# A change to a kernel

A Trainium2 kernel in raw Bass. Each change is traced through the code before it is run; then its result is given, and at the end why.

## The inputs

From the reference program:

~~~python
D_MODEL = 1024
BATCH = 1
SEQ = 512
DEPTH = 2
CHUNK = 64
Q_BLOCK = 128
N_MIXERS = 2
N_A = (DEPTH + 1) // 2
N_B = DEPTH // 2
MLA_HEADS = 8
MLA_NOPE = 128
MLA_ROPE = 64
MLA_V = 128
MLA_Q_RANK = 384
MLA_KV_RANK = 256
MLA_IN = MLA_Q_RANK + MLA_KV_RANK + MLA_ROPE
ROPE_THETA = 10000.0
DIFF_HEADS = 8
DIFF_HEAD_DIM = 64
DIFF_V = 2 * DIFF_HEAD_DIM
DIFF_IN = 3 * DIFF_HEADS * 2 * DIFF_HEAD_DIM
D_FF = -(-8 * D_MODEL // (3 * 256)) * 256
ALPHA = (2 * DEPTH) ** 0.25
BETA = (8 * DEPTH) ** -0.25
LN_EPS = 1e-5
RMS_EPS = 1e-6
NEG_BIG = -1e30
N_EVEN = (DEPTH + 1) // 2
N_ODD = DEPTH // 2
D_A = D_MODEL // 2
A_CONV = 3
D_B = D_MODEL // 2
POOL_WINDOWS = (2, 4, 8, 16)
POOL_GROUPS = len(POOL_WINDOWS)
POOL_GC = D_B // POOL_GROUPS
EV_IN = 3 * D_A + D_B
EV_MIX = D_A + D_B
D_C = D_MODEL // 2
HEAD_DIM = 64
H_C = D_C // HEAD_DIM
D_D = D_MODEL // 2
D_CONV = 31
OD_IN = 3 * D_C + H_C + 2 * D_D
OD_MIX = D_C + D_D
D_FF_2 = int(math.ceil((8 * D_MODEL / 3) / 256) * 256)
def setup_inputs(seed=0):
    out = dict(first_inputs(seed))
    for name, value in second_inputs(seed + 1).items():
        if name != "x":
            out[name + "_2"] = value
    return out
def setup_inputs(seed=0):
    import zlib
    import numpy as np
    out = dict(_drawn_inputs(seed))
    spreads = {}
    factors = {'mla_g_q': 8.0,
     'mla_g_kv': 8.0,
     'diff_lam_k1': 8.0,
     'diff_lam_q2': 8.0,
     'diff_g_sub': 23.6,
     'od_forget_b_2': 39.016,
     'od_dw_b_2': 8.0,
     'od_cn_g_2': 6.058,
     'od_cn_b_2': 8.0,
     'ev_pool_scale_2': 3.378}
    for name, (base, spread) in spreads.items():
        noise = np.random.default_rng([zlib.crc32(name.encode()), seed]).standard_normal(out[name].shape)
        drawn = base * np.exp(spread * noise) if base else spread * noise
        out[name] = __import__('jax').numpy.asarray(drawn.astype(out[name].dtype))
    for name, factor in factors.items():
        out[name] = (out[name] * factor).astype(out[name].dtype)
    return out
~~~

## The kernel

This version passes the check below. Parts that the changes do not touch are left out, as marked.

~~~python
import itertools
import math
from contextlib import ExitStack
import concourse.bass as bass
import numpy as np
from concourse import mybir
F32 = mybir.dt.float32
F32R = mybir.dt.float32r
ALU = mybir.AluOpType
ACT = mybir.ActivationFunctionType
P = 128
S = 512
NB = S // P
D = 1024
KD = D // P
D_FF = 2816
CHUNK = 8
# ... lines 18 to 21 left out
RING = 6144
# ... lines 23 to 96 left out
        off = PLACED.get((name, i))
# ... lines 98 to 105 left out
    for u, (name, i, size, off, over) in enumerate(UNITS):
# ... lines 107 to 121 left out
    name, i, size, off, over = UNITS[u]
# ... lines 123 to 140 left out
STEPS = [(t, k) for t in range(3) for k in range(KD)]
LATE_V = {2: 4, 4: 5, 6: 6, 7: 7}
def head_slots(h):
    if h == 6:
        steps, ends = STEPS, (0, 4, 6, 10, 12, 16, 18, 24, 24)
    else:
        steps, ends = STEPS[KD:] + STEPS[4 * (h % 2):4 * (h % 2) + 4], (0, 3, 5, 8, 10, 13, 15, 20, 20)
    return [steps[a:b] for a, b in zip(ends, ends[1:])]
# ... lines 149 to 151 left out
MLA_K = (2, 2, 2, 2, 3, 3, 3)
MLA_STEPS = [(t, k) for t in range(7) for k in range(MLA_K[t])]
MLA_SLOTS = (MLA_STEPS[0:3], MLA_STEPS[3:5], MLA_STEPS[5:8], MLA_STEPS[8:9], MLA_STEPS[9:12], MLA_STEPS[12:13], MLA_STEPS[13:17], [])
def finished(slot, depth):
    return [t for t, k in slot if k == depth[t] - 1]
# ... lines 157 to 159 left out
    def at(self, d=0):
        return self.n + d
    def add(self, k=1):
        self.n += k
def build(nc, x, xT, par, con, rcon, gb, w, out):
    ctx = ExitStack()
    with ctx:
        def sb(name, shape, dt=F32, stack=ctx):
            return stack.enter_context(nc.sbuf_tensor(name, shape, dt))
        def sem(name):
            return ctx.enter_context(nc.semaphore(name))
        parm = sb("parm", [P, NPAR])
        ones = sb("ones", [P, P])
        inverse = sb("inverse", [P, len(COUNTS)])
        neg_half = sb("neg_half", [P, NB])
# ... lines 175 to 180 stand in the diff
        moment = sb("moment", [P, NB, 2])
        tvar = sb("tvar", [P, NB])
        troot = sb("troot", [P, NB])
        sb("pad0", [P, PADDING[0]])
        raw = sb("raw", [P, RING])
        whi = sb("whi", [P, RING], F32R)
# ... lines 187 to 193 stand in the diff
        fPT1 = sb("fPT1", [P, NB, S], F32, idle)
        idle.close()
        idle = ExitStack()
        TD = [sb(f"TD{i}", [P, 32, 32], F32, idle) for i in range(len(BLOCKED))]
        idle.close()
        idle = ExitStack()
        mPT1 = sb("mPT1", [P, NB, S], F32, idle)
        idle.close()
        idle = ExitStack()
        dVS = sb("dVS", [P, NB, S], F32, idle)
        idle.close()
# ... lines 205 to 207 left out
        idle = ExitStack()
        BS = sb("BS", [P, 2048], F32, idle)
        idle.close()
# ... lines 211 to 230 left out
        idle = ExitStack()
        HH = sb("HH", [P, REST, S], F32R, idle)
        HL = sb("HL", [P, REST, S], F32R, idle)
        idle.close()
        silt = sb("silt", [P, NB, 2 * P], F32, ph)
        hft = sb("hft", [P, NB, 2 * P], F32, ph)
        HF = [sb(f"HF{c}", [P, CHUNK, S], F32, ph) for c in range(2)]
# ... lines 238 to 258 left out
        CH = sb("CH", [P, 5, S], F32R, ph)
# ... lines 260 to 267 left out
        mQN = [[sb(f"mQN{i}{m}", [P, S], F32, ph) for m in range(2)] for i in range(2)]
        mKN = [[sb(f"mKN{i}{m}", [P, S], F32, ph) for m in range(2)] for i in range(2)]
        mQR = [sb(f"mQR{i}", [P, S], F32, ph) for i in range(2)]
        mV = [[sb(f"mV{i}{m}", [P, NB, P], F32, ph) for m in range(2)] for i in range(2)]
# ... lines 272 to 290 left out
        idle = ExitStack()
        ect = sb("ect", [P, NB, 2 * P], F32, idle)
        ezt = sb("ezt", [P, NB, 2 * P], F32, idle)
        idle.close()
# ... lines 295 to 305 left out
        idle = ExitStack()
# ... lines 307 to 309 left out
        idle = ExitStack()
# ... lines 311 to 320 left out
        idle = ExitStack()
        fBD0 = sb("fBD0", [P, S], F32, idle)
        idle.close()
# ... lines 324 to 334 left out
        bank = [ctx.enter_context(nc.psum_tensor(f"bank{i}", [P, S], F32)) for i in range(8)]
# ... lines 336 to 343 left out
        tile_done = sem("tile_done")
        tile_free = sem("tile_free")
# ... lines 346 to 355 left out
        va_free = sem("va_free")
# ... lines 357 to 374 left out
        xn_ready = sem("xn_ready")
# ... lines 376 to 420 left out
        def _(sp):
            chunk = 3 * P
            for k in range(KD):
                sp.dma_start(raw[:, k * chunk:(k + 1) * chunk], w["mla_in"][0, :, k * chunk:(k + 1) * chunk])\
                  .then_inc(first_in[k], 16)
                sp.dma_start(xs[:, k, :], xT[k]).then_inc(first_in[k], 16)
            sp.dma_start(raw[:, 3072:6144], w["mla_in"][1]).then_inc(raw_ready[1], 16)
            sp.dma_start(parm[:], par).then_inc(par_in, 16)
            sp.dma_start(cons[:], con).then_inc(par_in, 16)
            sp.dma_start(rtab[:], rcon).then_inc(par_in, 16)
            def load(u):
                name, i, size, off, overlaps = UNITS[u]
                plain, sums = raw_free(u)
                sp.wait_ge(lo_ready, plain)
                if sums:
                    sp.wait_ge(bsum_ready, sums)
                sp.dma_start(raw[:, off:off + size], w[name][i, :, 0:size]).then_inc(raw_ready[u % SEMS], 16)
            def load_norm(norm):
                sp.wait_ge(*((xn_ready, 8 * norm) if norm else (va_free, 16)))
                if norm == 2:
                    sp.wait_ge(va_free, 25)
                if norm == 6:
                    sp.wait_ge(va_free, 44)
                sp.dma_start(GB[:], gb[norm]).then_inc(gb_in, 16)
            norms = Count()
            for u in range(2, len(UNITS)):
                load(u)
                if u == FIRST_UNIT["mla_o"] + 2:
                    sp.wait_ge(w_used, FIRST_UNIT["mla_o"])
                    for t in range(NB):
                        sp.dma_start(X[:, t, :], x[t]).then_inc(x_in, 16)
# ... lines 452 to 454 left out
            for t in range(NB):
                for d in range(2):
                    sp.wait_ge(xn_ready, 8 * 7 + 2 * t + d + 1)
                    sp.dma_start(out[t, :, d * HALF:(d + 1) * HALF], X[:, t, d * HALF:(d + 1) * HALF]).then_inc(stored, 16)
            sp.wait_ge(stored, 16 * 2 * NB)
        @block.scalar
        def _(act):
            unit, tiles, srcs, auxf, gates, small = (Count() for _ in range(6))
            def split_w(n=1):
                for _ in range(n):
# ... lines 465 to 469 left out
                    act.copy(whi[:, off:off + size], raw[:, off:off + size]).then_inc(hi_ready, 1)
                    unit.add()
            def split_block(q):
# ... lines 473 to 475 left out
                if q % 7 in SUMS:
                    act.wait_ge(bsum_ready, sums_to(q))
                    act.copy(whi[:, off:off + size], BS[:]).then_inc(bsum_hi, 1)
                else:
                    act.wait_ge(raw_ready[unit.n % SEMS], 16 * (unit.n // SEMS + (1 if unit.n % SEMS else 0)))
                    act.copy(whi[:, off:off + size], raw[:, off:off + size]).then_inc(bsum_hi, 1)
                unit.add()
            def split_x(dst, src):
                act.wait_ge(src_ready, srcs.at(1))
                act.copy(dst, src).then_inc(act_hi, 1)
                srcs.add()
            def split_at(dst, src, sem_, value):
                act.wait_ge(sem_, value)
                act.copy(dst, src).then_inc(act_hi, 1)
# ... lines 490 to 506 left out
            def ffn(last=False):
                split_w(2)
                for t in range(NB):
                    act.wait_ge(tile_done, tiles.at(t + 1))
# ... lines 511 to 513 left out
                for n in range(2, FFN_UNITS - 1):
# ... lines 515 to 519 left out
                    elif n + 2 < FFN_UNITS or not last:
# ... lines 521 to 523 left out
                    if n < DOWN_AT and FFN_ORDER[n][0] == "gu":
                        j, i = FFN_ORDER[n][1], gates.n % 2
                        act.wait_ge(tile_done, tiles.at(1))
                        if gates.n >= 2:
                            act.wait_ge(tile_free, tiles.at(-2))
# ... lines 529 to 533 left out
                        if j >= 2 * CHUNK:
                            act.wait_ge(tile_free, tiles.at())
# ... lines 536 to 544 left out
            for k in range(KD):
                act.wait_ge(first_in[k], 32)
                act.copy(whi[:, k * chunk:(k + 1) * chunk], raw[:, k * chunk:(k + 1) * chunk])\
# ... lines 548 to 554 left out
            for j, b, t in LATENT_TILES:
                act.wait_ge(tile_done, t)
                act.activation(CH[:, j, :], bank[b][:], ACT.Copy, scale=pcol("g_c", j)).then_inc(act_hi, 1)
# ... lines 558 to 565 left out
            rows_, trx, vax, recx, probs = (Count() for _ in range(5))
# ... lines 567 to 583 left out
            act.activation(qscale[:], root[:], ACT.Copy, scale=-MLA_SCALE).then_inc(qscale_ready, 1)
            for m in range(2):
                act.wait_ge(tile_done, tiles.at(6 + m))
                act.wait_ge(tile_free, tiles.at(5 + m))
                act.copy(mQN[0][m][:], bank[(3, 0)[m]][:]).then_inc(tile_free, 1)
            tiles.add(7)
            def mla_high(p):
                for m in range(2):
                    vax.add()
                    act.wait_ge(va_done, vax.at())
                    act.copy(XH[:, 2 * p + m, :], bank[6 + m][:]).then_inc(oh_ready, 1)
            for s in range(17):
                p, qb = divmod(s, 4)
                if s < 16:
                    for m in range(2):
                        c = 2 * (s % 2) + m
                        exp_row(mL[s % 2][m][:, 0:(qb + 1) * P], negmax[:, c:c + 1], rowsum[:, c:c + 1])
                    sums_inverted()
# ... lines 602 to 609 stand in the diff
                    keep_p(mPT[m], 6 + m, (s - 1) % 4)
                if qb == 1 and p < 3 or s in (12, 13):
                    split_w()
                if p < 3 and qb == 3:
# ... lines 614 to 624 left out
            def high_head(h):
                vax.add()
                act.wait_ge(va_done, vax.at())
# ... lines 628 to 632 left out
            for s in range(33):
                h, j = divmod(s, 4)
                if s < 32:
# ... lines 636 to 640 left out
                    if j == 0 and h in LATE_V or j == 1 and h:
                        vax.add()
# ... lines 643 to 655 left out
            vax.add()
# ... lines 657 to 662 left out
            for t in range(NB):
                act.wait_ge(tile_done, tiles.at(t + 1))
# ... lines 665 to 670 left out
            for j in range(4):
                split_at(EPH[:, j, :], EY[:, 4 + j, :], tile_free, tiles.at(j + 1))
# ... lines 673 to 675 left out
            for j in range(4):
                split_at(EAH[:, j, :], EY[:, j, :], tile_free, tiles.at(j - 3))
# ... lines 678 to 689 left out
            def sigmoid(i):
                act.wait_ge(tile_done, tiles.at(2))
                act.wait_ge(tile_free, tiles.at())
# ... lines 693 to 696 left out
            for t in range(NB):
                act.wait_ge(tile_done, tiles.at(t + 1))
# ... lines 699 to 711 left out
            act.wait_ge(tile_free, tiles.at())
# ... lines 713 to 745 left out
            act.wait_ge(tile_free, tiles.at())
# ... lines 747 to 753 left out
            def odd_high(k):
                vax.add()
                act.wait_ge(va_done, vax.at())
                act.copy((fYH if k < 2 else XH)[:, k, :], bank[6][:]).then_inc(oh_ready, 1)
            for s in range(17):
                p, qb = divmod(s, 4)
                if s < 16:
# ... lines 761 to 768 left out
                    if qb == 0:
                        vax.add()
# ... lines 771 to 782 left out
                if s == 6:
                    act.wait_ge(cn_ready, 1)
                    for t in range(NB):
                        act.activation(fz[t][:, 0:S], fz[t][:, 0:S], ACT.Identity, bias=st[:, 3 * NB + t:3 * NB + t + 1],
                                       scale=root[:, t:t + 1]).then_inc(rows_scaled, 1)
# ... lines 788 to 795 left out
                if s == 12:
                    act.wait_ge(tile_free, tiles.at())
# ... lines 798 to 809 left out
        def _(pool):
            unit, his, whis = Count(), Count(), Count()
            def split_w(n=1):
                for _ in range(n):
                    name, i, size, off, overlaps = UNITS[unit.n]
                    pool.wait_ge(hi_ready, whis.at(1))
                    pool.tensor_tensor(wlo[:, off:off + size], raw[:, off:off + size],
                                       whi[:, off:off + size].bitcast(F32), ALU.subtract).then_inc(lo_ready, 1)
# ... lines 818 to 821 left out
                pool.memset(relay[:], 0.0).then_inc(lo_ready, 1)
                unit.add()
            def split_x(dst, src, hi):
                pool.wait_ge(act_hi, his.at(1))
# ... lines 826 to 832 stand in the diff
            def layer_norm():
                for t in range(NB):
                    norms.add()
                    pool.wait_ge(tvar_ready, norms.at())
# ... lines 837 to 841 left out
            def ffn(last=False):
                pool.wait_ge(xn_ready, 2 * norms.n)
                split_w(3)
                for n in range(2, FFN_UNITS - 1):
# ... lines 846 to 851 left out
                    elif n + 2 < FFN_UNITS or not last:
# ... lines 853 to 862 left out
            for k in range(KD):
                part = slice(k * chunk, (k + 1) * chunk)
# ... lines 865 to 868 left out
                pool.tensor_tensor(wlo[:, part], raw[:, part], whi[:, part].bitcast(F32), ALU.subtract)\
                    .then_inc(first_lo if k < KD - 1 else lo_ready, 1)
            unit.add()
            whis.add()
            relay_split()
            def add_squares(j, k, ready):
# ... lines 875 to 881 stand in the diff
            add_squares(0, 2, 5).then_inc(squares_summed, 1)
            inverse_root()
            his.add(5)
            split_w(8)
# ... lines 886 to 888 left out
            pool.wait_ge(xn_ready, 2 * norms.n)
            split_w(3)
            for h in range(9):
                if h < 8:
                    split_w()
                if h:
                    inverse_root()
# ... lines 896 to 901 left out
            pool.wait_ge(xn_ready, 2 * norms.n)
# ... lines 903 to 915 left out
            pool.wait_ge(xn_ready, 2 * norms.n)
            def tap_weights(i):
                pool.tensor_tensor(TD[i][:], stack.unsqueeze(1).to_broadcast([P, 32, 32]),
                                   pcol_block("taps", i).unsqueeze(2).to_broadcast([P, 32, 32]), ALU.mult).then_inc(td_ready, 1)
# ... lines 920 to 932 left out
            inverse_root()
# ... lines 934 to 945 left out
        def _(pe):
# ... lines 947 to 959 left out
            def release(ins):
                if used_up[0]:
                    ins.then_inc(w_used, used_up[0])
                    used_up[0] = 0
            def claim(b):
                if b in freed:
                    pe.wait_ge(*freed[b])
            def tile_end(ins, b):
                ins.then_inc(tile_done, 1)
                tiles.add()
                freed[b] = (tile_free, tiles.n)
            def product(out, off, xh, xl, start, stop):
                release(pe.matmul(out, whi[:, off:off + P], xh, start=start, stop=False))
                pe.matmul(out, whi[:, off:off + P], xl, start=False, stop=False)
                return pe.matmul(out, wlo[:, off:off + P], xh, start=False, stop=stop)
            def tile(b, offs, xh=XH, xl=XL):
                claim(b)
                for k, off in enumerate(offs):
                    ins = product(bank[b][:], off, xh[:, k, :], xl[:, k, :], k == 0, k == len(offs) - 1)
                tile_end(ins, b)
# ... lines 980 to 983 left out
            def opening(nt, ks=range(KD)):
# ... lines 985 to 987 left out
                for k in ks:
                    if k % 4 == 0:
                        pe.wait_ge(xh_ready, norms.at(k // 4 - 1))
                    for which in (whi, wlo):
                        for t in range(nt):
                            if k == 0 and which is whi:
                                claim(t)
# ... lines 995 to 1006 left out
            def token_product(b, t, off, xh, xl, start, stop):
                rows = slice(t * P, (t + 1) * P)
# ... lines 1009 to 1047 left out
            def v_transposes(b, src, ready):
                pe.wait_ge(tile_free, ready)
                claim(b)
                for i in range(NB):
                    ins = pe.transpose(bank[b][:, i * P:(i + 1) * P], src[:, i * P:(i + 1) * P], ident)
                value_end(ins, b)
# ... lines 1054 to 1057 left out
            def last_units(units, source, depth, b0, pair, values=False):
# ... lines 1059 to 1075 left out
                for t in range(NB):
                    for i, ks in enumerate(units[-2:]):
                        if t == 0 and i == 1:
                            offs.append(begin_unit(0))
                        if ks[0] == 0:
                            claim(b0 + t)
# ... lines 1082 to 1088 left out
                elif values:
# ... lines 1090 to 1092 left out
            def out_part(offs, sets, source, t, i):
                if i == 0:
                    claim(4 + t)
# ... lines 1096 to 1114 left out
            def early_units(b0=4, behind=1):
                def part(t, i, off):
                    rows, out, ks = slice(t * P, (t + 1) * P), bank[b0 + t][:], range(4 * i, 4 * i + 4)
                    pe.wait_ge(xh_ready, norms.at(2 * t + i + 1))
                    if i == 0:
                        claim(b0 + t)
                    for k in ks:
                        cols = slice(off + k % 4 * HALF, off + k % 4 * HALF + HALF)
                        release(pe.matmul(out, XH[:, k, rows], whi[:, cols], start=k == 0, stop=False))
                        pe.matmul(out, XH[:, k, rows], wlo[:, cols], start=False, stop=False)
                    pe.wait_ge(xl_ready, norms.at(2 * t + i + 1))
                    for k in ks:
                        cols = slice(off + k % 4 * HALF, off + k % 4 * HALF + HALF)
                        ins = pe.matmul(out, XL[:, k, rows], whi[:, cols], start=False, stop=k == KD - 1)
                    if i:
                        tile_end(ins, b0 + t)
# ... lines 1131 to 1142 left out
            def early_transposes():
                pe.wait_ge(tile_free, tiles.at(-2))
                for e in range(2):
                    claim(4 + e)
# ... lines 1147 to 1152 left out
            def token_transposes(t):
                if norms.n == 14 * NB:
                    return
                for d in range(2):
                    b = tb0[0] + (2 * t + d) % 4
                    pe.wait_ge(xn_ready, norms.at(2 * t + d + 1))
                    claim(b)
# ... lines 1160 to 1180 left out
            def spread(b, src):
                for q in range(NB):
                    ins = pe.matmul(bank[b][:, q * P:(q + 1) * P], src[:, q:q + 1].to_broadcast([P, P]), ident,
                                    start=True, stop=True)
                ins.then_inc(norm_out, 1)
# ... lines 1186 to 1192 stand in the diff
            def strassen(q):
                off, i = begin_unit(), q % 2
                pe.wait_ge(asum_lo, q + 1)
                for r in range(2):
                    b, rows = 4 + 2 * i + r, slice(r * P, (r + 1) * P)
                    claim(b)
                    for k in range(4):
                        cols = slice(off + k * HALF, off + (k + 1) * HALF)
                        release(pe.matmul(bank[b][:], AH[i][:, k, rows], whi[:, cols], start=k == 0, stop=False))
                        pe.matmul(bank[b][:], AL[i][:, k, rows], whi[:, cols], start=False, stop=False)
                        ins = pe.matmul(bank[b][:], AH[i][:, k, rows], wlo[:, cols], start=False, stop=k == 3)
# ... lines 1204 to 1226 left out
            def transposes(dst_bank, src, n, ready, value):
                pe.wait_ge(ready, value)
                claim(dst_bank)
# ... lines 1230 to 1232 left out
            def steps(off, slot, depth, offset, xh, xl, banks, xbase=None):
                for t, k in slot:
                    if k == 0:
                        claim(banks[t])
                    kx = k + (xbase[t] if xbase else 0)
                    ins = product(bank[banks[t]][:], off + offset(t, k), xh[:, kx, :], xl[:, kx, :], k == 0, k == depth[t] - 1)
                    if k == depth[t] - 1:
                        tile_end(ins, banks[t])
            def value_product(A, v, rows, cols, behind):
                pe.wait_ge(aux_free, aux.at(-behind))
                claim(7)
                for kb in range(NB):
                    ins = pe.matmul(bank[7][rows, kb * P:S], v[:, kb, cols], A["PT"][:, kb, kb * P:S],
# ... lines 1246 to 1249 left out
            for t in range(3):
                pe.matmul(bank[t][:], whi[:, t * P:(t + 1) * P], XH[:, 0, :], start=True, stop=False)
                pe.matmul(bank[t][:], whi[:, t * P:(t + 1) * P], XL[:, 0, :], start=False, stop=False)
            pe.wait_ge(first_lo, 1)
            for t in range(3):
                pe.matmul(bank[t][:], wlo[:, t * P:(t + 1) * P], XH[:, 0, :], start=False, stop=False)
            for k in range(1, KD):
# ... lines 1257 to 1261 left out
                for t in range(3):
                    ins = product(bank[t][:], (k * 3 + t) * P, XH[:, k, :], XL[:, k, :], k == 0, k == KD - 1)
                    if k == KD - 1:
                        tile_end(ins, t)
# ... lines 1266 to 1270 left out
            for t in range(3):
                tile((3, 0, 1)[t], [off + (k * 3 + t) * P for k in range(KD)])
                if t == 0:
                    mean_squares(5, 3, KVR, 1)
                if t == 1:
# ... lines 1276 to 1283 stand in the diff
            mean_squares(5, 0, QR, 3)
            mla_steps(off, MLA_STEPS[5:8])
            for k in range(3):
                pe.wait_ge(tile_free, 4 + k)
                mla_steps(off, MLA_STEPS[8 + k:9 + k])
            mla_steps(off, MLA_STEPS[11:])
            out_ready = {}
            def mla_attend(p):
                for m in range(2):
                    pe.wait_ge(tr_free, trs.at(m - 1))
                    claim(6 + m)
                    value_end(attend(6 + m, slice(0, P), mV[p % 2][m], slice(0, P), mPT[m]), 6 + m)
                    out_ready[2 * p + m] = (va_free, vas.n)
            def mla_out(k):
                out_k(off, k % 4, *attended(k), out_ready[k], k == 0, k == KD - 1)
# ... lines 1299 to 1307 stand in the diff
                if s == 14:
                    off = begin_unit()
                for m in range(2):
                    claim(4 + m)
                    pe.matmul(bank[4 + m][:, 0:n], mQN[i][m][:, qb * P:n], mKN[i][m][:, 0:n], start=True, stop=False)
                if qb == 0:
                    pe.wait_ge(rope_ready, p + 2)
# ... lines 1315 to 1323 stand in the diff
                    mla_steps(off, MLA_SLOTS[2 * qb])
                else:
                    mla_out((0, 2, 4, 5)[qb])
                for m in range(2) if s else ():
# ... lines 1328 to 1330 left out
                elif qb < 2:
# ... lines 1332 to 1342 left out
            def pair_steps(off, slot):
                steps(off, slot, (KD,) * 3, pair_offset, XH, XL, (0, 1, 2))
            def head_steps(off, h, i):
                def offset(t, k):
                    return (k * 2 + t - 1) * P if t else (2 * KD + (k if h == 6 else k % 4)) * P
                steps(off, DIFF_SLOTS[h][i], (KD,) * 3, offset, XH, XL, (0, 1, 2))
            def head_transposes(h):
                pe.wait_ge(va_free, vas.n)
                claim(7)
# ... lines 1352 to 1354 left out
                out_ready[h] = (va_free, vas.n)
            out_ready = {}
            def diff_attend(h):
                pe.wait_ge(tr_free, trs.n)
                claim(7)
                v, cols = (dVS, slice(h * P, (h + 1) * P)) if h < 4 else (dV[h % 2], slice(0, P))
                for t in range(NB):
                    rows = slice(t * P, (t + 1) * P)
                    for kb in range(t + 1):
                        ins = pe.matmul(bank[7][:, rows], dPT[:, kb, rows], v[:, kb, cols], start=kb == 0, stop=kb == t)
# ... lines 1365 to 1370 left out
            for s in range(32):
                h, j = divmod(s, 4)
                i, n = h % 2, (j + 1) * P
                if j == 0:
                    pe.wait_ge(tile_free, tiles.at(-1 if h in (2, 4, 6) else 0))
# ... lines 1376 to 1380 left out
                claim(4)
                claim(5)
                for m in range(2):
                    half = slice(64 * m, 64 * m + 64)
# ... lines 1385 to 1392 left out
                if j == 0 and h in LATE_V:
                    v_transposes(7, dVT, dvt_ready)
# ... lines 1395 to 1400 left out
                elif j < 2:
# ... lines 1402 to 1427 left out
            pe.wait_ge(tile_free, tiles.at(-1))
            for e in range(2):
                claim(4 + e)
# ... lines 1431 to 1495 left out
            for k in range(KD):
                if k == 3:
                    pe.wait_ge(tile_free, gated)
# ... lines 1499 to 1516 left out
            for s in range(16):
# ... lines 1518 to 1522 left out
                if qb == 0:
                    pe.wait_ge(tile_free, tiles.at())
# ... lines 1525 to 1566 left out
        def _(dve):
            tiles, aux, los, steps, exps, gates, outs, roots, smalls, accs, norms, lgs, vas, recs, ohs = (Count() for _ in range(15))
            earlies = Count()
            def link(ins):
                ins.then_inc(step, 1)
                steps.add()
                dve.wait_ge(step, steps.at())
            def take(op, n=1):
                dve.wait_ge(tile_done, tiles.at(n))
                op().then_inc(tile_free, n)
# ... lines 1577 to 1611 left out
            def token_norm(b0, tbanks, scale):
# ... lines 1613 to 1616 left out
                for t in range(NB):
# ... lines 1618 to 1626 left out
                    for d in range(2):
                        dve.scalar_tensor_tensor(xhalf(t, d), xhalf(t, d), moment[:, t, 0:1], GB[:, d * HALF:(d + 1) * HALF],
                                                 ALU.subtract, ALU.mult).then_inc(step, 1)
                        steps.add()
                    dve.wait_ge(troot_ready, 4 * norms.n + t + 1)
                    for d in range(2):
                        dve.wait_ge(step, steps.at(d - 1))
                        dve.scalar_tensor_tensor(xhalf(t, d), xhalf(t, d), troot[:, t:t + 1], GB[:, D + d * HALF:D + (d + 1) * HALF],
                                                 ALU.mult, ALU.add).then_inc(xn_ready, 1)
# ... lines 1636 to 1653 left out
            def low_block(q):
# ... lines 1655 to 1657 left out
                dve.tensor_tensor(wlo[:, off:off + 2048], src, whi[:, off:off + 2048].bitcast(F32), ALU.subtract).then_inc(bsum_lo, 1)
            def left_sum(q):
                first, second, sign = PRODUCTS[q % 7][0:3]
                c = q // 7 % 2
                if sign:
                    if q:
                        dve.wait_ge(asum_lo, 7 * ((q - 1) // 7) + max(i for i in LEFT_SUMS if i <= (q - 1) % 7) + 1)
                    dve.wait_ge(tile_free, tiles.at())
# ... lines 1666 to 1685 left out
            def ffn():
                for t in range(NB):
                    dve.wait_ge(gate_done, gates.at(t + 1))
                    take(lambda: dve.tensor_tensor(hft[:, t, :], silt[:, t, :], bank[4 + t][:, 2 * P:4 * P], ALU.mult))
                gates.add(NB)
                for n in range(2, DOWN_AT + 1):
# ... lines 1692 to 1701 left out
                    if n < DOWN_AT and FFN_ORDER[n][0] == "gu":
                        j = FFN_ORDER[n][1]
                        dst = HF[j // CHUNK][:, j % CHUNK, :] if j < 2 * CHUNK else sil[j % 2][:]
                        dve.wait_ge(gate_done, gates.at(1))
                        take(lambda: dve.tensor_tensor(dst, sil[j % 2][:], bank[2 * (j % 2) + 1][:], ALU.mult), 2)
# ... lines 1707 to 1711 left out
            def take_value(op):
                dve.wait_ge(va_done, vas.at(1))
                op().then_inc(va_free, 1)
                vas.add()
            def low_value(k, b):
                ohs.add()
                dve.wait_ge(oh_ready, ohs.at())
                take_value(lambda: dve.tensor_tensor(XL[:, k, :], bank[b][:], XH[:, k, :].bitcast(F32), ALU.subtract))
# ... lines 1720 to 1736 left out
            def normalise(A, i, qb, col):
# ... lines 1738 to 1742 left out
                dve.tensor_scalar(row, row, A["rinv"][:, col:col + 1], None, ALU.mult).then_inc(p_ready, 1)
# ... lines 1744 to 1747 left out
            def keep_values(dst, b=6):
                take_aux(lambda: dve.tensor_copy(dst[:].rearrange("p k d -> p (k d)"), bank[b][:]))
# ... lines 1750 to 1754 left out
            link(dve.tensor_copy(whi[:, 3072:6144], raw[:, 3072:6144]))
            dve.tensor_tensor(wlo[:, 3072:6144], raw[:, 3072:6144], whi[:, 3072:6144].bitcast(F32),
                              ALU.subtract).then_inc(dve_split, 1)
            dve.wait_ge(par_in, 48)
            dve.tensor_tensor(lam[:, 0:2], parm[:, PCOL["lam"]:PCOL["lam"] + 4:2], parm[:, PCOL["lam"] + 1:PCOL["lam"] + 4:2],
                              ALU.mult).then_inc(small_dve, 1)
            dve.tensor_scalar(gsub[:], pcol("g_sub"), 1.0 - LAMBDA_INIT, None, ALU.mult)
            cosT, sinT, maskT = (rtab[:, RCOL[n]:RCOL[n] + S] for n in ("cos", "sin", "mask"))
            def rope(dst, b):
                dve.wait_ge(tile_done, tiles.at(1))
                for q in range(4):
                    a, o = 32 * q, 32 * (q ^ 1)
                    dve.tensor_tensor(shift[o:o + 32, :], bank[b][a:a + 32, :], sinT[a:a + 32, :], ALU.mult).then_inc(step, 1)
                    steps.add()
                take(lambda: dve.tensor_tensor(dst[:], bank[b][:], cosT, ALU.mult))
                dve.wait_ge(step, steps.at())
                dve.wait_ge(tile_free, tiles.at())
                dve.tensor_tensor(dst[:], dst[:], shift[:], ALU.add).then_inc(rope_ready, 1)
            def low_latent(n):
                j, b, t = LATENT_TILES[n]
                dve.wait_ge(squared, n + 1)
                take(lambda: dve.scalar_tensor_tensor(CL[:, j, :], bank[b][:], pcol("g_c", j), CH[:, j, :].bitcast(F32),
                                                      ALU.mult, ALU.subtract))
            def keep_root(dst, b):
                from_pe()
                link(dve.tensor_copy(dst[:], bank[b][:]))
# ... lines 1781 to 1791 left out
            ropes.add()
            def mla_tile(i, t):
                b = (2, 3, 0, 1, 2, 3, 0)[t]
                if t == 4:
                    dve.wait_ge(rope_ready, ropes.at())
# ... lines 1797 to 1804 stand in the diff
            for t in range(4):
                mla_tile(0, t)
            mla_tile(0, 4)
            tiles.add(2)
            dve.wait_ge(qscale_ready, 1)
            for s in range(17):
                p, qb = divmod(s, 4)
                i, c = p % 2, 2 * (s % 2)
# ... lines 1813 to 1820 stand in the diff
                    for m in range(2):
                        low_value(2 * (p - 1) + m, 6 + m)
                for t in finished(MLA_SLOTS[2 * qb] + MLA_SLOTS[2 * qb + 1], MLA_K) if p < 3 else ():
                    mla_tile((p + 1) % 2, t)
# ... lines 1825 to 1831 left out
            def weights_of_row(s, j):
# ... lines 1833 to 1836 left out
                link(dve.tensor_scalar(ratio[:, i:i + 1], rowsum[:, c:c + 1], rinv[:, c + 1:c + 2], lam[:, 7:8], ALU.mult, ALU.mult))
                second = bank[3] if s < 28 else bank[5] if s == 31 else dL[i][1]
                dve.scalar_tensor_tensor(dL[i][0][:, 0:n], second[:, 0:n], ratio[:, i:i + 1], dL[i][0][:, 0:n],
                                         ALU.mult, ALU.add).then_inc(p_ready, 1)
                link(dve.tensor_scalar(es[:, e:e + 1], rowsum[:, c:c + 1], rowsum[:, c:c + 1], RMS_EPS, ALU.mult, ALU.mult))
            def head_squares(h):
# ... lines 1843 to 1848 left out
                link(dve.scalar_tensor_tensor(moment[:], means, P / 2.0, means, ALU.mult, ALU.mult))
                link(dve.tensor_tensor(moment[:], moment[:], spreads, ALU.add))
                link(dve.tensor_tensor(tvar[:], moment[:, :, 0], moment[:, :, 1], ALU.add))
                dve.scalar_tensor_tensor(st[:, 2 * NB:3 * NB], tvar[:], 1.0 / P, es[:, e:e + NB], ALU.mult, ALU.add).then_inc(var_ready, 1)
                roots.add()
            def head_rows(h):
                dve.wait_ge(root_ready, roots.at())
                take_value(lambda: dve.tensor_tensor(dO[:], bank[7][:].rearrange("p (t d) -> p t d", d=P),
                                                     root[:].unsqueeze(2).to_broadcast([P, NB, P]), ALU.mult))
            def low_head(h):
                ohs.add()
                dve.wait_ge(oh_ready, ohs.at())
                take_value(lambda: dve.scalar_tensor_tensor(YL[:, h, :], bank[7][:], gsub[:], YH[:, h, :].bitcast(F32), ALU.mult, ALU.subtract))
# ... lines 1862 to 1865 left out
            for s in range(32):
# ... lines 1867 to 1874 left out
                if j == 0 and h in LATE_V:
                    take_value(lambda: dve.tensor_copy(dV[LATE_V[h] % 2][:].rearrange("p k d -> p (k d)"), bank[7][:]))
# ... lines 1877 to 1898 left out
            def pool_tile(i):
# ... lines 1900 to 1902 left out
                dve.wait_ge(tile_free, tiles.at())
                src = eu[0]
                for d in range(i + 1):
                    dst = eu[1 + d % 2]
                    link(dve.tensor_tensor(dst[:, PADW:], src[:, PADW:], src[:, PADW - 2 ** d:PADW - 2 ** d + S], ALU.add))
                    src = dst
                link(dve.scalar_tensor_tensor(EP[:, i, PADW:], src[:, 2 * PADW:], 1.0 / WINDOWS[i], eu[0][:, 2 * PADW:], ALU.mult, ALU.subtract))
                link(dve.tensor_tensor(EP[:, i, 0:PADW], src[:, PADW:2 * PADW], cons[:, CCOL["invcnt"] + 16 * i:CCOL["invcnt"] + 16 * i + 16], ALU.mult))
                dve.tensor_tensor(EP[:, i, 0:PADW], EP[:, i, 0:PADW], eu[0][:, PADW:2 * PADW], ALU.subtract).then_inc(src_ready, 1)
            def conv_tile(i):
                y = EY[:, i, :]
                link(dve.tensor_scalar(y, ez[:, 0:S], conv_col(0, i), None, ALU.mult))
                for k in (1, 2):
                    link(dve.scalar_tensor_tensor(y, ez[:, k:k + S], conv_col(k, i), y, ALU.mult, ALU.add))
            for t in range(NB):
                dve.wait_ge(ec_ready, t + 1)
                take(lambda: dve.tensor_tensor(ezt[:, t, :], bank[t][:, 2 * P:4 * P], ect[:, t, :], ALU.mult))
# ... lines 1920 to 1926 left out
            for i in (2, 3):
                b = (6, 4)[i - 2]
                copy_tile(ec[:], b)
                dve.wait_ge(tile_free, tiles.at())
                take(lambda: dve.tensor_tensor(ez[:, 2:2 + S], bank[b + 1][:], ec[:], ALU.mult))
                dve.wait_ge(tile_free, tiles.at())
# ... lines 1933 to 1946 left out
            def glu(i):
# ... lines 1948 to 1950 left out
                dve.wait_ge(tile_free, tiles.at())
# ... lines 1952 to 2008 left out
            for s in range(17):
# ... lines 2010 to 2033 left out
                if s == 5:
# ... lines 2035 to 2038 left out
                    dve.scalar_tensor_tensor(st[:, 3 * NB:4 * NB], moment[:, :, 0], -1.0, root[:], ALU.mult, ALU.mult).then_inc(cn_ready, 1)
# ... lines 2040 to 2154 left out
~~~

## The check

Each version is built for the chip and then run in the instruction-level simulator with its race detector on. The run must end, and the outputs must be finite and agree with the reference within bounds. A version can fail by a data race, a semaphore race, a deadlock, NaN or inf, wrong values, a read of memory that it has not written, or a refusal by the build. The simulator fills memory that was never written with NaN and refuses most reads of bytes that still belong to an earlier tile. The race detector takes semaphore waits and drains, with what follows from them, as order. Queue order serves between TensorE's matmuls and transposes, except in the row-tile case below; on another engine it does not order a compute instruction's write after an earlier compute instruction's read, whatever the distance. It also counts as data races, when nothing orders them, two engines on one PSUM bank and 32-partition quadrant, reads included; two matmuls from different row tiles of one tiling mode into one bank and quadrant; and two Pool instructions in which different Q7 cores both read or both write the same 16 partitions, the cores being counted from each operand's start partition. A wait on an engine's compute instruction covers its earlier compute instructions. Most reads of SBUF or PSUM bytes last written under another tensor's name are refused, padding included.

## Change 1, to the kernel above

~~~diff
--- before.py
+++ after.py
@@ -175,6 +175,7 @@
         st = sb("st", [P, 4 * NB])
         root = sb("root", [P, NB])
         qscale = sb("qscale", [P, NB])
+        kvroot = sb("kvroot", [P, NB])
         gsub = sb("gsub", [P, 1])
         lam = sb("lam", [P, 8])
         stats = sb("stats", [P, NB, 2, 6])
@@ -187,7 +188,6 @@
         wlo = sb("wlo", [P, RING], F32R)
         idle = ExitStack()
         CL = sb("CL", [P, 5, S], F32R, idle)
-        mVT = [sb(f"mVT{m}", [P, S], F32, idle) for m in range(2)]
         idle.close()
         X = sb("X", [P, NB, D])
         idle = ExitStack()
@@ -602,8 +602,6 @@
                     for m in range(2):
                         c = 2 * (s % 2) + m
                         scale_row(mL[s % 2][m][:, 0:(qb + 1) * P], rinv[:, c:c + 1])
-                if qb == 0 and s < 16:
-                    vax.add(2)
                 if qb == 1 and p:
                     mla_high(p - 1)
                 for m in range(2) if s else ():
@@ -826,7 +824,7 @@
                 pool.tensor_tensor(dst, src, hi.bitcast(F32), ALU.subtract).then_inc(act_lo, 1)
                 his.add()
             vars_, norms = Count(), Count()
-            def inverse_root():
+            def inverse_root(root=root):
                 vars_.add()
                 pool.wait_ge(var_ready, vars_.at())
                 pool.tensor_tensor(root[:], st[:, 2 * NB:3 * NB], neg_half[:], ALU.pow).then_inc(root_ready, 1)
@@ -875,7 +873,7 @@
                 pool.wait_ge(squared, ready)
                 return pool.tensor_tensor(squares[:, j, :], squares[:, j, :], squares[:, k, :], ALU.add)
             add_squares(3, 4, 2).then_inc(squares_summed, 1)
-            inverse_root()
+            inverse_root(kvroot)
             split_w()
             add_squares(0, 1, 4).then_inc(squares_summed, 1)
             pool.wait_ge(squares_summed, 2)
@@ -1186,7 +1184,7 @@
             def spread_root(b):
                 roots.add()
                 pe.wait_ge(root_ready, roots.at())
-                spread(b, root)
+                spread(b, kvroot)
             def hidden(k):
                 return HH[:, k, :], HL[:, k, :]
             ffns = Count()
@@ -1276,8 +1274,24 @@
                     spread_root(7)
             def mla_offset(t, k):
                 return (k * 4 + t) * P if t < 4 else 8 * P + (k * 3 + t - 4) * P
+            def mla_values(off, t, u):
+                if u == 0:
+                    claim(t - 2)
+                n = 2 * (t - 2) + u
+                rows, out = slice(n * P, (n + 1) * P), bank[t - 2][:, 2 * u * P:2 * (u + 1) * P]
+                for k in range(2):
+                    w = slice(off + mla_offset(2, k), off + mla_offset(2, k) + 2 * P)
+                    release(pe.matmul(out, CH[:, 3 + k, rows], whi[:, w], start=k == 0, stop=False))
+                    pe.matmul(out, CL[:, 3 + k, rows], whi[:, w], start=False, stop=False)
+                    ins = pe.matmul(out, CH[:, 3 + k, rows], wlo[:, w], start=False, stop=k == 1)
+                if u == 1:
+                    tile_end(ins, t - 2)
             def mla_steps(off, slot):
-                steps(off, slot, MLA_K, mla_offset, CH, CL, (2, 3, 0, 1, 2, 3, 0), (3, 3, 3, 3, 0, 0, 0))
+                for t, k in slot:
+                    if t in (2, 3):
+                        mla_values(off, t, k)
+                    else:
+                        steps(off, [(t, k)], MLA_K, mla_offset, CH, CL, (2, 3, 0, 1, 2, 3, 0), (3, 3, 3, 3, 0, 0, 0))
             off = begin_unit()
             pe.wait_ge(tile_free, 2)
             mla_steps(off, MLA_STEPS[0:5])
@@ -1299,9 +1313,6 @@
             for s in range(16):
                 p, qb = divmod(s, 4)
                 i, n = p % 2, (qb + 1) * P
-                if s == 0:
-                    for m in range(2):
-                        v_transposes(6 + m, mVT[m], tiles.at(-3))
                 if qb == 0:
                     pe.wait_ge(tile_free, tiles.at())
                     off = begin_unit()
@@ -1315,9 +1326,6 @@
                 for m in range(2):
                     half = slice(64 * m, 64 * m + 64)
                     logit_end(pe.matmul(bank[4 + m][:, 0:n], mQR[i][half, qb * P:n], KR[half, 0:n], start=False, stop=True), 4 + m)
-                if qb == 0 and p:
-                    for m in range(2):
-                        v_transposes(6 + m, mVT[m], tiles.at())
                 if qb == 1 and p:
                     mla_attend(p - 1)
                 if p < 3:
@@ -1797,8 +1805,17 @@
                     rope(mQR[i], b)
                     ropes.add()
                 else:
-                    dst = (mKN[i][0], mKN[i][1], mVT[0], mVT[1], None, mQN[i][0], mQN[i][1])[t]
-                    if t < 4:
+                    dst = (mKN[i][0], mKN[i][1], None, None, None, mQN[i][0], mQN[i][1])[t]
+                    if t in (2, 3):
+                        dve.wait_ge(tile_done, tiles.at(1))
+                        for u in range(2):
+                            n = 2 * (t - 2) + u
+                            for m in range(2):
+                                c = (2 * u + m) * P
+                                ins = dve.tensor_scalar(mV[i][m][:, n, :], bank[b][:, c:c + P], kvroot[:, n:n + 1], None, ALU.mult)
+                        ins.then_inc(tile_free, 1)
+                        tiles.add()
+                    elif t < 4:
                         take(lambda: dve.tensor_tensor(dst[:], bank[b][:], kv_root[:], ALU.mult))
                     else:
                         copy_tile(dst[:], b)
@@ -1813,8 +1830,6 @@
                 for m in range(2) if s < 16 else ():
                     n = (qb + 1) * P
                     row_logits(mL[s % 2][m][:, 0:n], 4 + m, n, maskT, qscale[:, qb:qb + 1], negmax[:, c + m:c + m + 1])
-                for m in range(2) if qb == 0 and p < 4 else ():
-                    take_value(lambda: dve.tensor_copy(mV[i][m][:].rearrange("p k d -> p (k d)"), bank[6 + m][:]))
                 if s < 16:
                     inverse_sums(c)
                 if qb == 1 and p or s == 16:
~~~

### Trace

1. Hunks in order.
 - Adds `kvroot` [P, NB] F32 in SBUF, 16 bytes per partition.
 - Drops `mVT` (2 × 2 KiB) from the idle region that `X` later covers.
 - ACT: drops `vax.add(2)` at qb == 0, s < 16.
 - Pool: `inverse_root` gets a target argument; its first call writes `kvroot`.
 - PE: `spread_root` reads `kvroot`.
 - PE: new `mla_values` on banks 0 and 1 with tokens on partitions; `mla_steps` dispatches t = 2, 3 to it.
 - PE: two `v_transposes` blocks on banks 6 and 7 go (s == 0; qb == 0 with p > 0).
 - DVE: `mla_tile` for t = 2, 3 writes `mV` with `kvroot` as pointer scalar.
 - DVE: the two `take_value` copies into `mV` at qb == 0 go.

2. Are the indices of the new product right? `mla_offset(2, k)` is (4k+2)·P, and 2·P columns from there cover the old t = 2 and t = 3 blocks, the V columns of both heads. The stationary operand is `CH[:, 3 + k, rows]`, so the output is 128 tokens by 256 columns. For t = 2: u = 0 gives n = 0 in bank 0 columns 0:256, and u = 1 gives n = 1 in columns 256:512. For t = 3, n = 2 and 3 go to bank 1. DVE's b = (2,3,0,1,...)[t] gives 0 and 1, with c = (2u+m)·P. Writer and reader agree.

3. Does the second `start` in a bank spoil the first group? The PSUM page of the Trainium skill states that `first_mm` clears the bits of the whole 2 KiB bank in the written quadrants, not the data. Group u = 0 runs both k before u = 1 starts, so nothing is left to accumulate when its bits go. The output of 256 fp32 columns stays within one bank. No loss here.

4. Is the scale right? `spread` puts `src[j, q]` at column q·P + j, so column n of the root tensor holds tokens n·P to n·P + 127. In the new layout these are the partitions, and `kvroot[:, n:n + 1]` is the matching per-partition scalar. `spread_root` waits for `root_ready` before it reads `kvroot`. DVE's `keep_root` follows `from_pe()`, and `kv_root` is already consumed at t = 0, 1, ahead of t = 2. Pool's write is therefore ordered before the DVE read through PE, subject to the left-out placement of `keep_root`.

5. Is an `mV` buffer overwritten while it is read? `MLA_STEPS` puts t2 at indices 4 and 5 and t3 at 6 and 7. Slots 2 and 3 (indices 5 to 8), at qb == 1, finish both. At p = 1 DVE then writes `mV[0]`. In that same step PE first runs `mla_attend(0)`, which reads `mV[0]`, and only then `mla_steps(off, MLA_SLOTS[2 * qb])`. DVE's `dve.wait_ge(tile_done, tiles.at(1))` waits on a later PE instruction, which covers the attend. The case p = 2 is alike with `mV[1]`, and p = 0 writes `mV[1]` for the first time. Ordered.

 The four `tensor_scalar` per tile write distinct blocks, and the increment sits on the last one. Each t still gives one `tile_done` and one `tile_free`, so `tiles` keeps its numbering.

6. Which counters lose increments? The removed `v_transposes` end in `value_end`, which feeds `va_done`; the removed `take_value` increments `va_free`. Removed per engine: PE 2 at s = 0 and 2 at each of s = 4, 8, 12, 8 in all; DVE 2 at qb == 0 for p < 4, 8; ACT `vax.add(2)` at s = 0, 4, 8, 12, 8. The relative counters `vas` and `vax` stay in step across the three engines. `out_ready[...] = (va_free, vas.n)` follows by itself.

7. Does any wait name `va_free` by an absolute number? SP holds three: `(va_free, 16)` for norm 0, `sp.wait_ge(va_free, 25)` for norm 2, and `sp.wait_ge(va_free, 44)` for norm 6. No hunk touches them.

 Before the change the MLA phase gave 8 increments from the V copies. It gave 8 more from `low_value(2 * (p - 1) + m, 6 + m)`: two each at s = 5, 9, 13 and 16. The sum of 16 is exactly the constant for norm 0. After the change only the `low_value` increments remain: 2 after s = 5, 4 after s = 9, 6 after s = 13, 8 after s = 16.

8. Can `va_free` still reach 16 before norm 0 needs its table? `load_norm(0)` is what issues `sp.dma_start(GB[:], gb[norm])` for the first norm. That norm's `token_norm` reads `GB[:, d * HALF:...]` on DVE and produces `xn_ready`. The next printed users of `va_free` are `take_value` calls in the differential section (`head_rows`, `low_head`, the `LATE_V` copies), which come after that norm and its feed-forward on DVE's queue. The feed-forward's printed `take` increments `tile_free`, not `va_free`.

 So DVE needs `GB` before its ninth `va_free` increment, while SP needs the sixteenth before it loads `GB`. DVE's wait on `gb_in` and the place of the `load_norm` call are left out. SP runs its own stream in order, however, and stays at this wait with `va_free` at 8, so its later weight loads and the final stores are never issued either. Even if DVE went through the norm without a wait, the weights behind the blocked SP would not arrive.

9. Remaining places. `CL` is still read by mla units only, and `X` is still loaded behind `w_used` at `FIRST_UNIT["mla_o"]`. `mVT` has no printed user left. Pool's default argument `root=root` binds the outer tensor, so later calls keep writing `root`, which ACT reads for `qscale`. The SBUF operands of `tensor_scalar` with a PSUM input are legal on VectorE. Other parts of the `ph` stack around `mV` are left out and are not guessed at.

10. Weighing. The new product, scale and buffer reuse all close. The fault is the stale threshold in `load_norm`: 16 against 8 increments available before the dependent work. It holds on every schedule, since it is a count and not a timing. The waits for 25 and 44 are stale by the same 8 but lie behind it. The forecast is that SP waits for ever at norm 0, DVE and the other engines stall after the MLA phase, and the run ends as a deadlock.

Verdict before the run: it deadlocks (chance of passing: 3 in 100).

### Result

The version deadlocked.

~~~text
DeadlockException: Deadlock detected!
simulate(): machine quiescent with 16 timeline(s) still parked — deadlock:
  Core 0: DVE waits for SP, SP waits for DVE.
  Core 0: DVE is stuck at I-14974 (TensorScalarPtr, kernel.py:1636): gb_in
~~~

## Trying a fix

Steps 7, 8 and 10 found this. DVE's instruction I-14974, parked on `gb_in`, waits for the table that SP withholds at `(va_free, 16)`, with 8 available. Each threshold in `load_norm` must lose the eight removed increments: 16, 25 and 44 become 8, 17 and 36.

~~~diff
--- before.py
+++ after.py
@@ -437,9 +437,9 @@
                 sp.dma_start(raw[:, off:off + size], w[name][i, :, 0:size]).then_inc(raw_ready[u % SEMS], 16)
             def load_norm(norm):
-                sp.wait_ge(*((xn_ready, 8 * norm) if norm else (va_free, 16)))
+                sp.wait_ge(*((xn_ready, 8 * norm) if norm else (va_free, 8)))
                 if norm == 2:
-                    sp.wait_ge(va_free, 25)
+                    sp.wait_ge(va_free, 17)
                 if norm == 6:
-                    sp.wait_ge(va_free, 44)
+                    sp.wait_ge(va_free, 36)
                 sp.dma_start(GB[:], gb[norm]).then_inc(gb_in, 16)
             norms = Count()
~~~

All eight removed increments came before norm 0, so subtracting 8 ties each wait to the same event as before: the last `low_value` of MLA for 8, and the same later `take_value` calls for 17 and 36. PE's `tile_free` wait at `qb == 0` also orders the `mV` writes before `mla_attend`. The remaining risk is an absolute count in a left-out line, or a numerical or race fault in the new product that the deadlock hid. A pass is likely. Chance of passing: 88 in 100.

The patched version passed the check.

The run confirms that the reported deadlock is gone and that nothing further showed in the simulator; the patched version was not run on a chip. The patch cures the fault: SP's waits mark the same increments as before the change, and the change stays whole, with no order added. Lowering 25 and 44 follows from the count, but no run tested either alone. The printed lines show no other literal `va_free` threshold.

## Why change 1 failed

The rule comes from the code's arithmetic: an absolute count marks the same event only while the number of increments up to that event stays the same. The V copies made the old literals right, since they raised `va_free` before the first norm. A chip would hang as well, since the Trainium skill's page on debugging hangs lists unsatisfiable semaphore waits as a cause; not run there.

The trace in hindsight. Steps 6 to 8 decided it, and their counts hold on a recount.

Step 8 rested on left-out lines for DVE's wait on `gb_in` and for the place of the `load_norm` call. The message settles the first. Step 4 left the placement of `keep_root` open, and step 9 the left-out parts of the `ph` stack around `mV`; the patched version keeps both unchanged and ran clean. Step 10 called the two later thresholds stale as well; no run tests them apart from the first constant.

To carry over. When a change removes or adds instructions that increment a shared semaphore, list every wait on that semaphore on every engine, including queues the change does not touch, and recount each absolute threshold; relative counters follow only where the change keeps each engine's count in step, as it did here by dropping `vax.add(2)` on ACT, and literals such as `(va_free, 16)` have to be changed by hand.
